# A change to a kernel

A Trainium2 kernel in Tile for eight cores. Each change is traced through the code before it is run; then its result is given, and at the end why.

## The inputs

From the reference program:

~~~python
D_MODEL = 1024
BATCH = 1
SEQ = 512
DEPTH = 2
GRID_W = 64
NA_HEADS = 8
NA_HEAD_DIM = 64
NA_WIDTH = NA_HEADS * NA_HEAD_DIM
NA_ROWS = 8
NA_COLS = 16
Q_BLOCK_COLS = 16
KEY_BAND_COLS = Q_BLOCK_COLS + NA_COLS
N_COL_BLOCKS = GRID_W // Q_BLOCK_COLS
F_GROUPS = 4
F_GROUP_DIM = 128
F_WIDTH = F_GROUPS * F_GROUP_DIM
IN_COLS = 3 * NA_WIDTH + F_WIDTH + 2 * D_MODEL
D_FF = 2816
RMS_EPS = 1e-6
kernel_name = "hybrid_na_fnet_macaron_encoder"
_drawn_inputs = setup_float32
def setup_float32(seed: int = 0) -> dict:
    key = jax.random.key(0)
    ks = jax.random.split(key, 20)
    L, D, F = DEPTH, D_MODEL, D_FF
    def w(k, shape, fan_in, mult=1.0):
        return jax.random.normal(k, shape, jnp.float32) * (mult * fan_in ** -0.5)
    def gain(k, shape):
        return 1.0 + 0.05 * jax.random.normal(k, shape, jnp.float32)
    return {
        "x": jax.random.normal(ks[0], (BATCH, SEQ, D), jnp.float32),
        "ffn1_norm": gain(ks[1], (L, D)),
        "ffn1_w_in": w(ks[2], (L, D, 2 * F), D),
        "ffn1_w_out": w(ks[3], (L, F, D), F),
        "mix_norm": gain(ks[4], (L, D)),
        "mix_w_in": w(ks[5], (L, D, IN_COLS), D),
        "mix_gate_bias": 0.1 * jax.random.normal(ks[6], (L, 2, D), jnp.float32),
        "na_rpb": 0.5 * jax.random.normal(ks[7], (L, NA_HEADS, 2 * NA_ROWS - 1, 2 * NA_COLS - 1), jnp.float32),
        "na_w_out": w(ks[8], (L, NA_WIDTH, D), NA_WIDTH),
        "f_w_out": w(ks[9], (L, F_WIDTH, D), F_WIDTH),
        "mix_w_o": w(ks[10], (L, D, D), D),
        "ffn2_norm": gain(ks[11], (L, D)),
        "ffn2_w_in": w(ks[12], (L, D, 2 * F), D),
        "ffn2_w_out": w(ks[13], (L, F, D), F),
        "final_norm": gain(ks[14], (D,)),
    }
def setup_float32(seed=0):
    import zlib
    import numpy as np
    out = dict(_drawn_inputs(seed))
    spreads = {}
    factors = {'mix_gate_bias': 2.792}
    for name, (base, spread) in spreads.items():
        noise = np.random.default_rng([zlib.crc32(name.encode()), seed]).standard_normal(out[name].shape)
        drawn = base * np.exp(spread * noise) if base else spread * noise
        out[name] = __import__('jax').numpy.asarray(drawn.astype(out[name].dtype))
    for name, factor in factors.items():
        out[name] = (out[name] * factor).astype(out[name].dtype)
    return out
def setup_inputs():
    return {k: jnp.asarray(v).astype(jnp.bfloat16) for k, v in setup_float32(0).items()}
~~~

## The kernel

This version passes the check below.

~~~python
import numpy as np
import ml_dtypes
from concourse import mybir
from concourse import bass
ALU = mybir.AluOpType
ACT = mybir.ActivationFunctionType
AX = mybir.AxisListType
BF = mybir.dt.bfloat16
F32 = mybir.dt.float32
F32R = mybir.dt.float32r
G8 = [list(range(8))]
NT, D, DFF, FS = 512, 1024, 2816, 352
EPS = 1e-6
def input_shard_spec():
    ax = ("core_a", "core_b", "hbm")
    col = (None, None, ax)
    return {
        "mix_norm": (None, ax),
        "ffn2_norm": (None, ax),
        "final_norm": (ax,),
        "mix_gate_bias": col,
        "na_rpb": (None, ax, None, None),
        "na_w_out": col,
        "f_w_out": col,
        "mix_w_o": col,
    }
def _consts():
    bf = ml_dtypes.bfloat16
    s = np.arange(NT)
    t = (s % 8) * 64 + s // 8
    ang = 2.0 * np.pi * ((t[:, None] * t[None, :]) % NT) / NT
    ct = (np.cos(ang) / np.sqrt(512.0)).reshape(4, 128, NT).transpose(1, 0, 2)
    st = (np.sin(ang) / np.sqrt(512.0)).reshape(4, 128, NT).transpose(1, 0, 2)
    dft = np.concatenate([ct, st], axis=1)
    e = np.arange(128)
    ad = 2.0 * np.pi * ((e[:, None] * e[None, :]) % 128) / 128
    cd = np.cos(ad) / np.sqrt(128.0)
    sd = -np.sin(ad) / np.sqrt(128.0)
    dd = np.stack([np.concatenate([cd[:, 0:64], sd[:, 0:64]], 1), np.concatenate([cd[:, 64:], sd[:, 64:]], 1)], 1)
    ident = np.eye(128)
    anti = np.eye(128)[::-1]
    mask = np.zeros((128, 3, 32, 8))
    for pi, off in enumerate((0, -8, -16)):
        j = (0, 1, 3)[pi]
        for p in range(128):
            q = 127 - p
            qcol = 16 * j + q // 8
            kcol = qcol - q // 8 + off + np.arange(32)
            ws = min(max(qcol - 8, 0), 48)
            ok = (kcol >= ws) & (kcol < ws + 16)
            mask[p, pi] = np.where(ok, 0.0, -1e30)[:, None]
    kperm = np.r_[8:24, 0:8, 24:32]
    mask[:, 1] = mask[:, 1][:, kperm]
    small = np.concatenate(
        [ident, anti, dd.reshape(128, 256), mask.reshape(128, 768)], axis=1
    )
    return dft.astype(bf), small.astype(bf), ident.astype(np.float32)
def kernel(tc, ins, outs):
    nc = tc.nc
    dft_np, small_np, _ = _consts()
    dft_d = nc.inline_tensor(dft_np, name="c_dft")
    small_d = nc.inline_tensor(small_np, name="c_small")
    from contextlib import ExitStack
    with ExitStack() as es:
        wp = es.enter_context(tc.sbuf_pool(name="wp", bufs=1))
        rp = es.enter_context(tc.sbuf_pool(name="rp", bufs=1))
        sp = es.enter_context(tc.sbuf_pool(name="sp", bufs=2))
        ps = es.enter_context(tc.psum_pool(name="ps", bufs=1))
        dp = es.enter_context(tc.tile_pool(name="dp", bufs=1, space=bass.MemoryType.DRAM))
        def mmtile(shape, dt=F32, name="mm"):
            return ps.tile(shape, dt, name=name, tag="mm", bufs=3)
        def wotile(shape, dt=F32, name="wo"):
            return ps.tile(shape, dt, name=name, tag="wo", bufs=4)
        rowg = wp.tile([8, 128], BF, name="rowg")
        identt = wp.tile([128, 128], BF, name="ident")
        from concourse.masks import make_identity
        make_identity(nc, identt[:])
        ident = identt[:]
        xins = [rp.tile([128, 2, D], BF, name=f"xin{h}", tag=f"yr{h}") for h in range(2)]
        xv = ins["x"][0].rearrange("(r i c) f -> i c r f", r=8, i=4, c=16)
        nc.sync.dma_start(out=xins[0][:, 0, 0:512], in_=xv[0][:, :, 0:512])
        nc.scalar.dma_start(out=xins[0][:, 1, 0:512], in_=xv[1][:, :, 0:512])
        nc.sync.dma_start(out=xins[0][:, 0, 512:1024], in_=xv[0][:, :, 512:1024])
        nc.scalar.dma_start(out=rowg[:], in_=ins["ffn1_norm"][0].rearrange("(k p) -> k p", p=128))
        nc.scalar.dma_start(out=xins[0][:, 1, 512:1024], in_=xv[1][:, :, 512:1024])
        pid = nc.sync.partition_id()
        win, wr, wo01, wo2 = {}, {}, {}, {}
        queue = []
        def pump(us, anchor):
            while queue and us > 0:
                cost, f, _ = queue.pop(0)
                d = f()
                us -= cost
                tc.add_manual_dep(d.ins, anchor.ins.name, mybir.DependencyInfo(mybir.DependencyClass.Sync, mybir.DependencyReason.DATA), reason="pace")
        def q(dst, src, cost=1.0):
            queue.append((cost, lambda: nc.sync.dma_start(out=dst, in_=src()), dst.tensor.name))
        def need(ap):
            left = [n for _, _, n in queue]
            assert ap.tensor.name not in left, (ap.tensor.name, left)
        def load_win(key, l):
            src = ins[f"{key}_w_in"][l].rearrange("(k p) (h f) -> p k h f", p=128, h=2)
            w = wp.tile([128, 8, 2 * FS], BF, name=f"win_{key}_{l}", tag="win", bufs=3)
            win[key, l] = w
            for kk in range(2):
                ks = slice(4 * kk, 4 * kk + 4)
                q(w[:, ks, 0:FS], lambda ks=ks: src[:, ks, 0, bass.ds(pid * FS, FS)], 1.08)
            if (key, l) == ("ffn1", 0):
                for kk in range(2):
                    ks = slice(4 * kk, 4 * kk + 4)
                    q(w[:, ks, FS : 2 * FS], lambda ks=ks: src[:, ks, 1, bass.ds(pid * FS, FS)], 1.08)
                return
            q(w[:, :, 448:704], lambda: src[:, :, 1, bass.ds(pid * FS, 256)], 1.5)
            q(w[:, :, 384:448], lambda: src[:, :, 1, bass.ds(pid * FS + 256, 64)], 0.73)
            q(w[:, :, 352:384], lambda: src[:, :, 1, bass.ds(pid * FS + 320, 32)], 0.36)
        def load_wr(key, l):
            t = wp.tile([128, 3, D], BF, name=f"wr_{key}_{l}", tag="wr", bufs=3)
            wr[key, l] = t
            src = ins[f"{key}_w_out"][l]
            for m in range(2):
                q(t[:, m, :], lambda m=m: src[bass.ds(pid * FS + 128 * m, 128), :], 0.73)
            q(t[0:96, 2, :], lambda: src[bass.ds(pid * FS + 256, 96), :], 0.55)
        def load_wc(key, l):
            so = ins[f"{key}_w_out"][l].rearrange("(r d) f -> d r f", r=8)
            a = wp.tile([128, 8, 2, 128], BF, name=f"wo01_{key}_{l}")
            b = wp.tile([96, 8, 128], BF, name=f"wo2_{key}_{l}")
            for m in range(2):
                q(a[:, :, m, :], lambda m=m: so[128 * m : 128 * m + 128][:, :, bass.ds(pid * 128, 128)], 1.46)
            q(b[:], lambda: so[256:352][:, :, bass.ds(pid * 128, 128)], 1.1)
            wo01[key, l], wo2[key, l] = a, b
        wvu, wqk, wg, naw, wf, wo = {}, {}, {}, {}, {}, {}
        dft = wp.tile([128, 8, NT], BF, name="dft")
        def load_mix(l):
            src = ins["mix_w_in"][l].rearrange("(k p) n -> p k n", p=128)
            vu = wp.tile([128, 8, 128], BF, name=f"wvu{l}")
            qk = wp.tile([128, 8, 128], BF, name=f"wqk{l}")
            g = wp.tile([128, 8, 2, 128], BF, name=f"wg{l}")
            for dst, off in ((qk[:, :, 0:64], 0), (qk[:, :, 64:128], 512), (vu[:, :, 0:64], 1024), (vu[:, :, 64:128], 1536)):
                q(dst, lambda off=off: src[:, :, off : off + 512][:, :, bass.ds(pid * 64, 64)], 0.73)
                if l == 0 and off > 0:
                    load_small2(off // 512 - 1)
            for s in range(2):
                q(g[:, :, s, :], lambda s=s: src[:, :, 2048 + 1024 * s : 3072 + 1024 * s][:, :, bass.ds(pid * 128, 128)], 1.46)
                if l == 0:
                    load_raw(0, 2 * s, 2 * s + 2)
            if l == 0:
                q(small[:], lambda: small_d[:, 128:1280], 0.9)
            f = wp.tile([128, 4, 128], BF, name=f"wf{l}")
            q(f[:], lambda: ins["f_w_out"][l].rearrange("(g e) f -> e g f", e=128), 0.73)
            na = wp.tile([128, 8, 128], BF, name=f"naw{l}")
            q(na[0:64], lambda: ins["na_w_out"][l].rearrange("(r d) f -> d r f", r=8), 0.73)
            if l == 0:
                load_raw(0, 4, 8)
            if l == 0:
                for s in range(4):
                    q(dft[:, 2 * s : 2 * s + 2, :], lambda s=s: dft_d[:, 2 * s : 2 * s + 2, :], 0.75)
            o = wp.tile([128, 8, 128], BF, name=f"wo{l}")
            q(o[:], lambda: ins["mix_w_o"][l].rearrange("(k p) f -> p k f", p=128), 1.46)
            wvu[l], wqk[l], wg[l], naw[l], wf[l], wo[l] = vu, qk, g, na, f, o
        biasm = {}
        gfb = wp.tile([128, 128], BF, name="gfb")
        cols = wp.tile([128, 9], F32, name="cols")
        colq = wp.tile([128, 9], F32, name="colq")
        hb = wp.tile([128, 4], F32, name="hb")
        identf = wp.tile([128, 128], F32, name="identf")
        small = wp.tile([128, 1152], BF, name="small")
        anti = small[:, 0:128]
        dd = small[:, 128:384].rearrange("p (h m) -> p h m", h=2)
        mask = small[:, 384:1152].rearrange("p (a c u) -> p a c u", a=3, u=8)
        rows = wp.tile([9, 128], BF, name="rows")
        raws = [rp.tile([128, 8, 48], BF, name=f"raw{l}") for l in range(2)]
        scr = dp.tile([1, 1024], BF, name="scr")
        xown = rp.tile([128, 4, 128], BF, name="xown", tag="ar02")
        def load_small():
            q(rows[0:2, :], lambda: ins["mix_norm"][:, :], 0.2)
            q(rows[2:4, :], lambda: ins["ffn2_norm"][:, :], 0.2)
            q(rows[4:8, :], lambda: ins["mix_gate_bias"].rearrange("l g f -> (l g) f"), 0.2)
            q(rows[8:9, :], lambda: ins["ffn1_norm"][1:2, bass.ds(pid * 128, 128)], 0.2)
        def load_small2(i):
            rflat = ins["na_rpb"].rearrange("l o a b -> o (l a b)")
            lo, n = ((16, 930), (0, 16), (946, 78))[i]
            q(scr[0:1, lo : lo + n], lambda: rflat[:, 0:n], 0.2)
        def load_raw(l, lo=0, hi=8):
            base = scr[0:1, :]
            for r in range(lo, hi):
                q(raws[l][r:128:8, :, :], lambda r=r: bass.AP(base.tensor, base.offset + l * 465 + r * 31, [[1, 16], [31, 8], [1, 48]]), 0.08)
        def prep_cols():
            need(rows[:])
            pcol = ps.tile([128, 9], BF, name="pcol", tag="st")
            nc.tensor.transpose(pcol[:], rows[:], ident[0:9, 0:9])
            nc.vector.tensor_copy(cols[:], pcol[:])
            nc.vector.tensor_scalar(out=hb[:], in0=cols[:, 4:8], scalar1=0.5, scalar2=None, op0=ALU.mult)
            nc.vector.tensor_scalar(out=colq[:, 0:2], in0=cols[:, 0:2], scalar1=0.5, scalar2=None, op0=ALU.mult)
            nc.vector.tensor_scalar(out=colq[:, 2:4], in0=cols[:, 2:4], scalar1=0.5, scalar2=None, op0=ALU.mult)
            nc.vector.tensor_scalar(out=colq[:, 8:9], in0=cols[:, 8:9], scalar1=0.5, scalar2=None, op0=ALU.mult)
        def prep_bias(l, pis=(0, 1, 2)):
            if 0 in pis:
                need(raws[l][:])
                need(small[:])
                biasm[l] = wp.tile([128, 3, 32, 8], BF, name=f"bm{l}")
            bm = biasm[l]
            for pi in pis:
                off = -8 * pi
                rv = raws[l][:, :, 16 + off : 48 + off].rearrange("p u k -> p k u")
                if pi == 1:
                    pieces = ((0, 16, rv[:, 8:24, :]), (16, 24, rv[:, 0:8, :]), (24, 32, rv[:, 24:32, :]))
                else:
                    pieces = ((0, 32, rv),)
                for lo, hi, v in pieces:
                    nc.vector.tensor_tensor(out=bm[:, pi, lo:hi, :], in0=v, in1=mask[:, pi, lo:hi, :], op=ALU.add)
        load_win("ffn1", 0)
        for _ in range(4):
            queue.pop(0)[1]()
        for i in (2, 3):
            nc.sync.dma_start(out=xins[1][:, i - 2, :], in_=xv[i])
        load_wr("ffn1", 0)
        for _ in range(3):
            queue.pop(0)[1]()
        xo = ins["x"][0].rearrange("(r i c) f -> i c r f", r=8, i=4, c=16)
        for i in range(4):
            q(xown[:, i, :], lambda i=i: xo[i][:, :, bass.ds(pid * 128, 128)], 0.4)
        load_small()
        for _ in range(8):
            queue.pop(0)[1]()
        load_mix(0)
        n0 = len(queue)
        load_win("ffn2", 0)
        load_wr("ffn2", 0)
        big = queue[n0:]
        del queue[n0:]
        load_raw(1)
        tiny = queue[n0:]
        del queue[n0:]
        wo_load = queue.pop()
        queue.append(big.pop(3))
        queue.append(tiny.pop(0))
        queue.append(wo_load)
        for i, e in enumerate(big):
            queue.append(e)
            if tiny:
                queue.append(tiny.pop(0))
        load_win("ffn1", 1)
        load_wr("ffn1", 1)
        load_mix(1)
        load_win("ffn2", 1)
        load_wc("ffn2", 1)
        q(gfb[:], lambda: ins["final_norm"][:].partition_broadcast(128), 0.3)
        onesc = wp.tile([128, 1], BF, name="onesc")
        nc.vector.memset(onesc[:], 1.0 / D)
        onesm = wp.tile([128, 128], F32R, name="onesm")
        nc.vector.memset(onesm[:].bitcast(F32), 1.0)
        mhalf = wp.tile([128, 2], F32, name="mhalf")
        nc.vector.memset(mhalf[:], -0.5)
        warm = wp.tile([128, 1], F32, name="warm")
        nc.scalar.activation(warm[:], onesc[:], ACT.Silu)
        class Rx:
            pass
        def rx_tiles():
            r = Rx()
            r.x = [rp.tile([128, 8, 256], BF, name=f"xr{h}", tag=f"xr{h}", bufs=2) for h in range(2)]
            r.s = [rp.tile([128, 8, 2], F32, name=f"sr{h}", tag=f"sr{h}", bufs=2) for h in range(2)]
            r.ss = [None, None]
            r.outs = [t[:] for t in r.x + r.s]
            return r
        def send(cc, sem, dst, src):
            inc = cc.remote_dma_broadcast_einops(dst, src, remote_sem=sem, repeat="R p f -> S p R f")
            cc.wait_inc(sem, inc, acquire=[dst])
        xT = wp.tile([128, NT], F32, name="xT")
        def xhalf(h):
            return xT[:, h * 256 : h * 256 + 256]
        def prescale(h, g):
            xg = sp.tile([128, 256], F32, name="xg")
            nc.scalar.activation(xg[:], xhalf(h), ACT.Copy, scale=cols[:, g : g + 1])
            return xg
        def emit_x(cc, sems, rx, h, g, po, xg, fac):
            np_ = len(sems) - 1
            w = 256 // np_
            for j in range(np_):
                js = slice(j * w, j * w + w)
                xs = sp.tile([128, w], BF, name="xs", tag="xs", bufs=3)
                nc.vector.scalar_tensor_tensor(out=xs[:], in0=po[j % len(po)][:, (j // len(po)) * w : (j // len(po)) * w + w], scalar=colq[:, g : g + 1], in1=xg[:, js], op0=ALU.mult, op1=ALU.add)
                send(cc, sems[j], rx.x[h][:, :, js], xs[:])
            xh = xhalf(h)
            pw_ = 256 // len(po)
            for j in range(len(po)):
                xj = xh[:, j * pw_ : j * pw_ + pw_]
                nc.vector.scalar_tensor_tensor(out=xj, in0=po[j][:, 0:pw_], scalar=fac, in1=xj, op0=ALU.mult, op1=ALU.add)
            sq = sp.tile([128, 256], BF, name="sq")
            nc.scalar.activation(sq[:], xh, ACT.Square)
            def stats():
                pst = ps.tile([128, 2], F32, name="pst", tag="st")
                for i in range(2):
                    nc.tensor.matmul(pst[:, i : i + 1], sq[:, i * 128 : i * 128 + 128], onesc[:], start=True, stop=True)
                sts = sp.tile([128, 2], F32, name="sts")
                nc.vector.tensor_scalar(out=sts[:], in0=pst[:], scalar1=EPS / 8, scalar2=None, op0=ALU.add)
                send(cc, sems[-1], rx.s[h][:], sts[:])
            return stats
        def rstd_cols(sview):
            ss = sp.tile([128, 2], F32, name="ss")
            nc.vector.tensor_reduce(out=ss[:], in_=sview.rearrange("p r i -> p i r"), axis=AX.X, op=ALU.add)
            return pow_cols(ss)
        def pow_cols(ss):
            rs = sp.tile([128, 2], F32, name="rs", bufs=4)
            nc.gpsimd.tensor_tensor(out=rs[:], in0=ss[:], in1=mhalf[:], op=ALU.pow)
            return rs
        def keep_warm(n):
            scratch = ps.tile([128, 256], F32, name="scratch", tag="st")
            for i in range(n):
                nc.tensor.matmul(scratch[:], ident, dft[:, i % 8, 0:256], start=True, stop=True)
            sink = sp.tile([128, 1], F32, name="sink")
            nc.vector.tensor_copy(sink[:], scratch[:, 0:1])
        class Rstd:
            def __init__(self, rx, h):
                self.rs = pow_cols(rx.ss[h]) if rx.ss[h] is not None else rstd_cols(rx.s[h][:])
                self.dg = sp.tile([128, 2, 128], F32R, name="dg")
                for i in range(2):
                    nc.vector.tensor_scalar(out=self.dg[:, i, :], in0=identf[:], scalar1=self.rs[:, i : i + 1], scalar2=None, op0=ALU.mult)
            def bcast(self):
                prb = ps.tile([128, 256], F32, name="prb", tag="st")
                nc.tensor.matmul(prb[:], onesm[:], self.dg[:].rearrange("p i f -> p (i f)"), start=True, stop=True)
                self.rb = sp.tile([128, 256], F32, name="rb", bufs=4)
                nc.scalar.copy(self.rb[:], prb[:])
        class Gated:
            def __init__(self, rx, w, h, bufs=6, packed=True):
                self.rx, self.w, self.h, self.pg, self.bufs = rx, w, h, {}, bufs
                self.R = None
                self.packed = packed
                self.od = (0, 2, 1) if packed else (0, 1, 2)
                self.a = [None] * 3
            def mm(self, m, s, t=0, nt=1):
                if m not in self.pg:
                    need(self.w[:])
                    self.pg[m] = mmtile([128, 384 if m == 2 and self.packed else 512], name="pg")
                pg, w, x = self.pg[m], self.w, self.rx.x[self.h]
                for k in range(8):
                    st, sp_ = k == 0, k == 7
                    if not self.packed:
                        M = 128 if m < 2 else 96
                        mm = nc.tensor.matmul(pg[0:M, 256 * s : 256 * s + 256], w[:, k, FS * s + m * 128 : FS * s + m * 128 + M], x[:, k, :], start=st, stop=sp_)
                    elif m < 2 or s == 0:
                        c = 256 if m == 2 else m * 128 + 448 * s
                        n = 256 // nt
                        mm = nc.tensor.matmul(pg[:, 256 * s + n * t : 256 * s + n * t + n], w[:, k, c : c + 128], x[:, k, n * t : n * t + n], start=st, stop=sp_)
                    else:
                        for t in range(2):
                            mm = nc.tensor.matmul(pg[64 * t : 64 * t + 64, 256:384], w[:, k, 384:448], x[:, k, 128 * t : 128 * t + 128], start=st, stop=sp_)
                return mm
            def evac(self, m):
                M = 128 if m < 2 else 96
                rb, pg = self.R.rb, self.pg[m]
                t12 = sp.tile([128, 2, 256], BF, name="t12")
                if m < 2 or not self.packed:
                    nc.vector.tensor_tensor(out=t12[0:M], in0=pg[0:M].rearrange("p (s t) -> p s t", s=2), in1=rb[0:M].unsqueeze(1).to_broadcast([M, 2, 256]), op=ALU.mult)
                else:
                    nc.vector.tensor_tensor(out=t12[0:96, 0, :], in0=pg[0:96, 0:256], in1=rb[0:96, :], op=ALU.mult)
                    nc.vector.tensor_tensor(out=t12[64:96, 1, :], in0=pg[96:128, 0:256], in1=rb[96:128, :], op=ALU.mult)
                    nc.vector.tensor_tensor(out=t12[0:64, 1, 0:128], in0=pg[0:64, 256:384], in1=rb[0:64, 0:128], op=ALU.mult)
                    nc.vector.tensor_tensor(out=t12[0:64, 1, 128:256], in0=pg[64:128, 256:384], in1=rb[64:128, 128:256], op=ALU.mult)
                sl = sp.tile([128, 256], BF, name="sl")
                nc.scalar.activation(sl[0:M], t12[0:M, 0, :], ACT.Silu)
                a = sp.tile([128, 256], BF, name="a", bufs=self.bufs)
                nc.vector.tensor_tensor(out=a[0:M], in0=sl[0:M], in1=t12[0:M, 1, :], op=ALU.mult)
                self.a[m] = a
        def wout_send(cc, sem, wrt, G, brt, hook=None):
            need(wrt[:])
            pw = [wotile([128, 2, 256], name="pw") for _ in range(4)]
            for n, m in enumerate(G.od):
                M = 128 if m < 2 else 96
                if n == 1 and hook is not None:
                    hook()
                for s8 in range(8):
                    mm = nc.tensor.matmul(pw[s8 // 2][:, s8 % 2, :], wrt[0:M, m, s8 * 128 : s8 * 128 + 128], G.a[m][0:M], start=(n == 0 and s8 % 2 == 0), stop=(n == 2), skip_group_check=True)
            bs = sp.tile([128, 8, 256], BF, name="bs")
            for b in range(4):
                if b % 2 == 1:
                    nc.scalar.copy(bs[:, 2 * b : 2 * b + 2, :], pw[b][:])
                else:
                    nc.vector.tensor_copy(bs[:, 2 * b : 2 * b + 2, :], pw[b][:])
            inc = cc.remote_dma_broadcast_einops(brt[:], bs[:], remote_sem=sem, rearrange="R p S f -> S p R f")
            cc.wait_inc(sem, inc, acquire=[brt[:]])
            return mm
        def preadd(brt):
            pre = sp.tile([128, 4, 256], BF, name="pre", bufs=1)
            nc.vector.tensor_tensor(out=pre[:], in0=brt[:, 0:4, :], in1=brt[:, 4:8, :], op=ALU.add)
            return pre
        def vsum(pre):
            s2 = sp.tile([128, 2, 256], BF, name="s2", bufs=1)
            nc.vector.tensor_tensor(out=s2[:], in0=pre[:, 0:2, :], in1=pre[:, 2:4, :], op=ALU.add)
            s1 = sp.tile([128, 256], F32, name="s1", bufs=1)
            nc.vector.tensor_tensor(out=s1[:], in0=s2[:, 0, :], in1=s2[:, 1, :], op=ALU.add)
            return s1
        def presum(pre, np_=1, alloc=wotile):
            w = 256 // np_
            po = [alloc([128, w], name="po") for j in range(np_)]
            for j in range(np_):
                for r in range(4):
                    nc.tensor.matmul(po[j][:], ident, pre[:, r, j * w : j * w + w], start=(r == 0), stop=(r == 3))
            return po
        def ffn_head(key, l, rx, pb=(2.2, 1.1), split=1):
            G0 = Gated(rx, win[key, l], 0)
            def s0():
                G0.R = Rstd(rx, 0)
                for t in range(split):
                    G0.mm(0, 0, t, split)
                    mm = G0.mm(0, 1, t, split)
                pump(pb[0], mm)
            def s1():
                G0.mm(G0.od[1], 0)
                G0.R.bcast()
            def s2():
                G0.evac(0)
                G0.mm(G0.od[1], 1)
            def s3():
                G0.evac(G0.od[1])
                G0.mm(G0.od[2], 0)
                mm = G0.mm(G0.od[2], 1)
                G0.evac(G0.od[2])
                pump(pb[1], mm)
            return G0, [s0, s1, s2, s3]
        def ffn_rs(key, l, rx, head, g, nxt, pb=(2.2, 1.1), mid=None, split=1):
            G0, stages = head
            for st in stages:
                st()
            wrt = wr[key, l]
            nrx = rx_tiles()
            br = [rp.tile([128, 8, 256], BF, name=f"br{h}", tag=f"fr{h}") for h in range(2)]
            with tc.collective(replica_groups=G8, sems=7, shared_outs=[t[:] for t in br] + nrx.outs) as cc:
                mm = wout_send(cc, cc.sems[0], wrt, G0, br[0])
                if mid is not None:
                    mid()
                xg = prescale(0, g)
                G1 = Gated(rx, win[key, l], 1, packed=(key, l) != ("ffn1", 0))
                G1.R = Rstd(rx, 1)
                G1.mm(0, 0)
                mm = G1.mm(0, 1)
                pump(pb[0], mm)
                _, mb, mc = G1.od
                G1.mm(mb, 0)
                G1.R.bcast()
                pre = preadd(br[0])
                G1.evac(0)
                G1.mm(mb, 1)
                po = presum(pre)
                ws = emit_x(cc, cc.sems[2:4], nrx, 0, g, po, xg, 0.5)
                G1.evac(mb)
                G1.mm(mc, 0)
                mm = G1.mm(mc, 1)
                G1.evac(mc)
                pump(pb[1], mm)
                wout_send(cc, cc.sems[1], wrt, G1, br[1], ws)
                xg = prescale(1, g)
                H = nxt(nrx)
                st = H[1]
                st[0]()
                st[1]()
                pre = preadd(br[1])
                st[2]()
                po = presum(pre, split)
                stats = emit_x(cc, cc.sems[4 : 5 + split], nrx, 1, g, po, xg, 0.5)
                st[3]()
                for f in st[4:5]:
                    f()
                stats()
                for f in st[5:]:
                    f()
                H[1][:] = []
            return nrx, H
        ARTAG = (("fr0", "fr1", "ar02"), ("yr0", "yr1", "ar12"))
        def ffn_last(key, l, rx, head):
            w, a01, a2 = win[key, l], wo01[key, l], wo2[key, l]
            ar = [[rp.tile([128 if m < 2 else 96, 8, 256], BF, name=f"ar{h}{m}", tag=ARTAG[h][m]) for m in range(3)] for h in range(2)]
            pieces = ((0, (0,)), (0, (1,)), (1, (0,)), (1, (1,)))
            wst = [rp.tile([128, 8, len(ii)], F32, name=f"wst{n}") for n, (_, ii) in enumerate(pieces)]
            wide = [rp.tile([128, 8, 128], BF, name=f"wide{n}", tag=("xr0", "xr1", "or1", "wide3")[n], bufs=(2, 2, 1, 1)[n]) for n in range(4)]
            with tc.collective(replica_groups=G8, sems=14, shared_outs=[t[:] for hh in ar for t in hh] + [t[:] for t in wide + wst]) as cc:
                for h in range(2):
                    G0 = head[0] if h == 0 else Gated(rx, w, h)
                    def fin(m):
                        G0.evac(m)
                        M = 128 if m < 2 else 96
                        send(cc, cc.sems[h * 3 + m], ar[h][m][:], G0.a[m][0:M])
                    if h == 1:
                        G0.R = R1
                        G0.mm(0, 0)
                        mm = G0.mm(0, 1)
                        pump(1.2, mm)
                    if h == 1:
                        G0.R.bcast()
                    _, mb, mc = G0.od
                    G0.mm(mb, 0)
                    if h == 0:
                        G0.R.bcast()
                    fin(0)
                    if h == 0:
                        R1 = Rstd(rx, 1)
                    G0.mm(mb, 1)
                    fin(mb)
                    G0.mm(mc, 0)
                    mm = G0.mm(mc, 1)
                    fin(mc)
                    pump(1.2, mm)
                xtok = rp.tile([128, 4, 128], F32, name="xtok", tag="or0")
                pxt = mmtile([128, 4, 128], name="pxt")
                for i in range(4):
                    nc.tensor.transpose(pxt[:, i, :], xT[:, i * 128 : i * 128 + 128], identf[:])
                nc.scalar.copy(xtok[:], pxt[:])
                rs = [None] * 4
                def piece(n, prev=None):
                    h, ii = pieces[n]
                    ni = len(ii)
                    po = mmtile([128, ni, 128], name="pot")
                    for i in ii:
                        for m in (0, 2, 1):
                            for r in range(8):
                                wt = a01[:, r, m, :] if m < 2 else a2[:, r, :]
                                nc.tensor.matmul(po[:, i - ii[0], :], ar[h][m][:, r, i * 128 : i * 128 + 128], wt, start=(m == 0 and r == 0), stop=(m == 1 and r == 7))
                    xn = sp.tile([128, ni, 128], F32, name="xn")
                    q0 = 2 * h + ii[0]
                    nc.vector.scalar_tensor_tensor(out=xn[:], in0=po[:], scalar=0.5, in1=xtok[:, q0 : q0 + ni, :], op0=ALU.mult, op1=ALU.add)
                    pay = sp.tile([128, ni, 128], BF, name="pay")
                    pss = sp.tile([128, ni], F32, name="pss")
                    junk = sp.tile([128, 128], F32, name="junk")
                    for i in range(ni):
                        nc.scalar.activation(junk[:], xn[:, i, :], ACT.Square, scale=1.0 / 32.0, accum_out=pss[:, i : i + 1])
                    nc.vector.tensor_tensor(out=pay[:], in0=xn[:], in1=gfb[:].unsqueeze(1).to_broadcast([128, ni, 128]), op=ALU.mult)
                    if prev is not None:
                        rstd_piece(prev)
                    pst = sp.tile([128, ni], F32, name="sts")
                    nc.vector.tensor_scalar(out=pst[:], in0=pss[:], scalar1=EPS / 8, scalar2=None, op0=ALU.add)
                    def sends():
                        send(cc, cc.sems[10 + n], wst[n][:], pst[:])
                        send(cc, cc.sems[6 + n], wide[n][:], pay[:].rearrange("p i f -> p (i f)"))
                    return sends
                def rstd_piece(n):
                    ni = len(pieces[n][1])
                    ss = sp.tile([128, ni], F32, name="ss")
                    nc.vector.tensor_reduce(out=ss[:], in_=wst[n][:].rearrange("p r i -> p i r"), axis=AX.X, op=ALU.add)
                    rs[n] = sp.tile([128, ni], F32, name="rs", bufs=4)
                    nc.gpsimd.tensor_tensor(out=rs[n][:], in0=ss[:], in1=mhalf[:, 0:ni], op=ALU.pow)
                def out_q(n, i):
                    final(2 * pieces[n][0] + pieces[n][1][i], wide[n][:, :, i * 128 : i * 128 + 128], rs[n][:, i : i + 1])
                piece(0)()
                piece(1, 0)()
                out_q(0, 0)
                piece(2, 1)()
                piece(3, 2)()
                out_q(1, 0)
                out_q(2, 0)
                rstd_piece(3)
                out_q(3, 0)
        def final(q4, src, rcol):
            ov = outs[0][0].rearrange("(r i c) f -> i c r f", r=8, i=4, c=16)
            o = sp.tile([128, 8, 128], BF, name="o", tag="o" if q4 < 2 else "bs")
            nc.vector.tensor_scalar(out=o[:, 0:6], in0=src[:, 0:6], scalar1=rcol, scalar2=None, op0=ALU.mult)
            nc.scalar.activation(o[:, 6:8], src[:, 6:8], ACT.Copy, scale=rcol)
            nc.sync.dma_start(out=ov[q4], in_=o[:].rearrange("p r f -> p (r f)"))
        KB = (0, 64, 192, 256)
        PAT = (0, 1, 1, 2)
        class Mix:
            pass
        def mix_proj(l, rx, M, h):
            xh = rx.x[h]
            hs = slice(h * 256, h * 256 + 256)
            box = {}
            def s0():
                need(wqk[l][:])
                need(wvu[l][:])
                box["R"] = R = Rstd(rx, h)
                M.rs[h] = R.rs
                pqk = box["pqk"] = mmtile([128, 256], name="pqk")
                pvu = box["pvu"] = mmtile([128, 2, 128], name="pvu")
                nt = 2 if h == 1 else 1
                n = 256 // nt
                for t in range(nt):
                    for k in range(8):
                        mm = nc.tensor.matmul(pqk[:, n * t : n * t + n], wqk[l][:, k, :], xh[:, k, n * t : n * t + n], start=(k == 0), stop=(k == 7))
                    if h == 1 and t == 0 and l == 1:
                        pump(4.4, mm)
                    for i in range(t * 2 // nt, (t + 1) * 2 // nt):
                        for k in range(8):
                            mm = nc.tensor.matmul(pvu[:, i, :], xh[:, k, i * 128 : i * 128 + 128], wvu[l][:, k, :], start=(k == 0), stop=(k == 7))
                if h == 0:
                    pump(1.0 if l else 0.8, mm)
            def s1():
                pass
            def s2():
                need(wg[l][:])
                pg = box["pg"] = mmtile([128, 2, 256], name="pga")
                if h == 1:
                    box["R"].bcast()
                for k in range(8):
                    nc.tensor.matmul(pg[:, 0, :], wg[l][:, k, 0, :], xh[:, k, :], start=(k == 0), stop=(k == 7))
                if h == 0:
                    box["R"].bcast()
            def gmm1(lo=0, hi=8):
                for k in range(lo, hi):
                    nc.tensor.matmul(box["pg"][:, 1, :], wg[l][:, k, 1, :], xh[:, k, :], start=(k == 0), stop=(k == 7))
            def s3():
                rb, rs, pqk, pvu = box["R"].rb, box["R"].rs, box["pqk"], box["pvu"]
                if h == 0:
                    gmm1()
                nc.vector.scalar_tensor_tensor(out=M.qT[:, hs], in0=pqk[0:64, :], scalar=0.125, in1=rb[0:64, :], op0=ALU.mult, op1=ALU.mult)
                nc.vector.tensor_tensor(out=M.kT[:, hs], in0=pqk[64:128, :], in1=rb[64:128, :], op=ALU.mult)
                for i in range(2):
                    nc.scalar.activation(M.vu[:, 2 * h + i, :], pvu[:, i, :], ACT.Copy, scale=rs[:, i : i + 1])
            def gates():
                rb, pg = box["R"].rb, box["pg"]
                zg = sp.tile([128, 2, 256], BF, name="zg", bufs=1)
                nc.vector.tensor_tensor(out=zg[:], in0=pg[:], in1=rb[:].unsqueeze(1).to_broadcast([128, 2, 256]), op=ALU.mult)
                for s in range(2):
                    nc.scalar.activation(M.thg[h][:, s, :], zg[:, s, :], ACT.Tanh, scale=0.5, bias=hb[:, 2 * l + s : 2 * l + s + 1])
            return [s0, s1, s2, s3], gates, gmm1
        def mix_head(l, rx):
            M = Mix()
            M.vu = sp.tile([128, 4, 128], BF, name="vu", bufs=1)
            M.vx = sp.tile([128, 2, 64], BF, name="vx", bufs=1)
            M.qT = sp.tile([64, NT], BF, name="qT", bufs=1)
            M.kT = sp.tile([64, NT], BF, name="kT", bufs=1)
            M.thg = [sp.tile([128, 2, 256], BF, name=f"thg{h}", bufs=1) for h in range(2)]
            M.rs = [None, None]
            M.pS = [None, None]
            st, gates, _ = mix_proj(l, rx, M, 0)
            M.gates0 = gates
            M.G = wp.tile([128, 8, 128], BF, name=f"G{l}")
            def g_mm():
                need(wf[l][:])
                for hf in range(2):
                    pG = wotile([128, 4, 128], name="pG")
                    for r4 in range(4):
                        r = hf * 4 + r4
                        nc.tensor.matmul(pG[:, r4, :], dd[:, r % 2, :], wf[l][:, r // 2, :], start=True, stop=True)
                    nc.scalar.copy(M.G[:, hf * 4 : hf * 4 + 4, :], pG[:])
            def filler():
                for h in range(2):
                    M.pS[h] = wotile([128, 2, 256], name="pS")
                    for jl in range(2):
                        j = 2 * h + jl
                        mm = nc.tensor.matmul(M.pS[h][:, jl, :], anti, biasm[l][:, PAT[j], :, :].rearrange("p c u -> p (c u)"), start=(jl == 0), stop=False, skip_group_check=True)
                        if j == 0 and l == 0:
                            pump(5.2, mm)
            def filler2():
                gates()
                need(naw[l][:])
                nc.vector.tensor_copy(naw[l][64:128], naw[l][0:64])
                nc.scalar.activation(warm[:], onesc[:], ACT.Exp)
            s2 = st[2]
            def s2g():
                s2()
                g_mm()
                if l == 0:
                    prep_bias(0, (0, 1))
            s3 = st[3]
            def s3b():
                if l == 0:
                    prep_bias(0, (2,))
                s3()
            st[2], st[3] = s2g, s3b
            st.append(filler)
            st.append(filler2)
            return M, st
        def mixer(l, rx, head, g, nxt):
            M, st = head
            for s in st:
                s()
            vu, vx, qT, kT, thg, G = M.vu, M.vx, M.qT, M.kT, M.thg, M.G
            fr = [rp.tile([128, 8, 256], BF, name=f"fr{h}", tag=f"fr{h}") for h in range(2)]
            orr = [rp.tile([128, 8, 128], BF, name=f"or{h}", tag=f"or{h}") for h in range(2)]
            yr = [rp.tile([128, 8, 256], BF, name=f"yr{h}", tag=f"yr{h}") for h in range(2)]
            nrx = rx_tiles()
            with tc.collective(replica_groups=G8, sems=13, shared_outs=[t[:] for t in fr + orr + yr] + nrx.outs) as cc:
                st1, gates1, gmm1 = mix_proj(l, rx, M, 1)
                pS = M.pS
                for s in st1:
                    s()
                for dst, src in ((vx[0:64, 0, :], vu[64:128, 0, 0:64]), (vx[64:128, 0, :], vu[0:64, 2, 0:64]), (vx[0:64, 1, :], vu[64:128, 1, 0:64]), (vx[64:128, 1, :], vu[0:64, 3, 0:64])):
                    nc.vector.tensor_copy(dst, src)
                def scores(h):
                    for jl in range(2):
                        j = 2 * h + jl
                        qj = qT[:, j * 128 : j * 128 + 128]
                        kj = kT[:, KB[j] : KB[j] + 256]
                        if j in (0, 3):
                            nc.tensor.matmul(pS[h][:, jl, :], qj, kj, start=False, stop=True, skip_group_check=True)
                        else:
                            nc.tensor.matmul(pS[h][:, jl, 0:128], qj, kj[:, 64:192], start=False, stop=False, skip_group_check=True)
                            nc.tensor.matmul(pS[h][:, jl, 128:256].rearrange("p (a b) -> p a b", a=2), qj, kj.rearrange("p (a b) -> p a b", b=64)[:, 0:4:3, :], start=False, stop=True, skip_group_check=True)
                scores(0)
                scores(1)
                need(dft[:])
                pf = wotile([128, NT], name="pf")
                for i in range(4):
                    for s in range(2):
                        mm = nc.tensor.matmul(pf[64 * s : 64 * s + 64, :], vu[:, i, 64:128], dft[:, 4 * s + i, :], start=(i == 0), stop=(i == 3))
                gmm1(0, 5)
                nmx, P, rsum, Pn = [None, None], [None, None], [None, None], [None, None]
                fs = [sp.tile([128, 256], BF, name="fs") for _ in range(2)]
                def exps(h):
                    P[h] = sp.tile([128, 2, 256], BF, name="P")
                    rsum[h] = sp.tile([128, 2], F32, name="rsum")
                    for jl in range(2):
                        nc.scalar.activation(P[h][:, jl, :], pS[h][:, jl, :], ACT.Exp, bias=nmx[h][:, jl : jl + 1], accum_out=rsum[h][:, jl : jl + 1])
                for h in range(2):
                    nmx[h] = sp.tile([128, 2], F32, name="nmx")
                    nc.vector.tensor_reduce(out=nmx[h][:], in_=pS[h][:], axis=AX.X, op=ALU.max, negate=True)
                    if h == 0:
                        exps(0)
                    else:
                        for i in range(2):
                            if i == 0:
                                nc.vector.tensor_copy(fs[i][:], pf[:, 256 * i : 256 * i + 256])
                            else:
                                nc.scalar.copy(fs[i][:], pf[:, 256 * i : 256 * i + 256])
                            send(cc, cc.sems[i], fr[i][:], fs[i][:])
                exps(1)
                vt = [[vu[:, 0, 0:64], vu[:, 1, 0:64]], [vu[:, 1, 0:64], vx[:, 0, :]], [vu[:, 2, 0:64], vx[:, 1, :]], [vu[:, 2, 0:64], vu[:, 3, 0:64]]]
                PT = [None, None]
                def norm_T(h):
                    rinv = sp.tile([128, 2], F32, name="rinv")
                    nc.vector.reciprocal(rinv[:], rsum[h][:])
                    Pn = sp.tile([128, 2, 256], BF, name="Pn")
                    for jl in range(2):
                        nc.vector.tensor_scalar(out=Pn[:, jl, :], in0=P[h][:, jl, :], scalar1=rinv[:, jl : jl + 1], scalar2=None, op0=ALU.mult)
                    pT = wotile([128, 2, 2, 128], BF, name="pT")
                    for jl in range(2):
                        for c in range(2):
                            nc.tensor.transpose(pT[:, jl, c, :], Pn[:, jl, c * 128 : c * 128 + 128], ident)
                    PT[h] = sp.tile([128, 2, 2, 128], BF, name="PT")
                    nc.vector.tensor_copy(PT[h][:], pT[:])
                def pv(h):
                    poo = wotile([128, 128], name="poo")
                    for c in range(2):
                        for jl in range(2):
                            mm = nc.tensor.matmul(poo[64 * jl : 64 * jl + 64, :], vt[2 * h + jl][c], PT[h][:, jl, c, :], start=(c == 0), stop=(c == 1))
                    os_ = sp.tile([128, 128], BF, name="os")
                    if h == 1 and l == 0:
                        pump(0.4, mm)
                    nc.scalar.copy(os_[:], poo[:])
                    send(cc, cc.sems[2 + h], orr[h][:], os_[:])
                y1 = [None, None]
                def yf(h, part):
                    if part == 0:
                        pyf[h] = mmtile([128, 256], name="pyf")
                    for r in range(4 * part, 4 * part + 4):
                        nc.tensor.matmul(pyf[h][:], G[:, r, :], fr[h][:, r, :], start=(r == 0), stop=(r == 7))
                    if part == 1 and h == 0:
                        yf_out(h)
                def yf_out(h):
                    y1[h] = sp.tile([128, 256], BF, name="y1")
                    nc.vector.scalar_tensor_tensor(out=y1[h][:], in0=thg[h][:, 1, :], scalar=1.0, in1=pyf[h][:], op0=ALU.add, op1=ALU.mult)
                def ya(h):
                    pya = [wotile([128, 128], name=f"pya{jl}") for jl in range(2)]
                    for r in range(8):
                        for jl in range(2):
                            nc.tensor.matmul(pya[jl][:], naw[l][64 * jl : 64 * jl + 64, r, :], orr[h][64 * jl : 64 * jl + 64, r, :], start=(r == 0), stop=(r == 7))
                    y2 = sp.tile([128, 256], BF, name="y2")
                    y = sp.tile([128, 256], BF, name="y")
                    for jl in range(2):
                        js = slice(jl * 128, jl * 128 + 128)
                        nc.vector.scalar_tensor_tensor(out=y2[:, js], in0=thg[h][:, 0, js], scalar=1.0, in1=pya[jl][:], op0=ALU.add, op1=ALU.mult)
                        nc.vector.tensor_tensor(out=y[:, js], in0=y1[h][:, js], in1=y2[:, js], op=ALU.add)
                        send(cc, cc.sems[4 + 2 * h + jl], yr[h][:, :, js], y[:, js])
                norm_T(0)
                gmm1(5, 8)
                pv(0)
                pyf = [None, None]
                yf(0, 0)
                norm_T(1)
                yf(0, 1)
                pv(1)
                gates1()
                xg = [prescale(h, g) for h in range(2)]
                nc.scalar.activation(warm[:], onesc[:], ACT.Silu)
                yf(1, 0)
                ya(0)
                yf(1, 1)
                yf_out(1)
                ya(1)
                keep_warm(6)
                for h in range(2):
                    need(wo[l][:])
                    pw = [wotile([128, 128 if h == 0 else 256], name="pwo") for _ in range(2 - h)]
                    w = 128
                    for j in range(256 // w):
                        for r in range(8):
                            mm = nc.tensor.matmul(pw[j][:] if h == 0 else pw[0][:, j * w : j * w + w], wo[l][:, r, :], yr[h][:, r, j * w : j * w + w], start=(r == 0), stop=(r == 7))
                    if h == 1:
                        stats()
                    stats = emit_x(cc, (cc.sems[8:11] if h == 0 else cc.sems[11:13]), nrx, h, g, pw, xg[h], 0.5)
                pump(3.3, mm)
                H = nxt(nrx)
                H[1].pop(0)()
                stats()
            return nrx, H
        ET = mybir.EngineType
        es.enter_context(tc.manual_schedule(engines={ET.PE, ET.Activation, ET.DVE, ET.Pool}))
        rx = rx_tiles()
        gc = wp.tile([128, 8], F32, name="gc")
        nc.vector.tensor_copy(identf[:], ident)
        pgc = ps.tile([128, 8], BF, name="pgc", tag="st")
        def x_in(h):
            pts = []
            for kk in range(4):
                pt = wotile([128, 2, 256], BF, name="pt")
                for k2 in range(2):
                    for i in range(2):
                        nc.tensor.transpose(pt[:, k2, i * 128 : i * 128 + 128], xins[h][:, i, (2 * kk + k2) * 128 : (2 * kk + k2) * 128 + 128], ident)
                pts.append(pt)
                if h == 0 and kk == 0:
                    nc.tensor.transpose(pgc[:], rowg[:], ident[0:8, 0:8])
                    nc.vector.tensor_copy(gc[:], pgc[:])
                for k2 in range(2):
                    k = 2 * kk + k2
                    if kk % 2 == 0:
                        nc.vector.tensor_scalar(out=rx.x[h][:, k, :], in0=pt[:, k2, :], scalar1=gc[:, k : k + 1], scalar2=None, op0=ALU.mult)
                    else:
                        nc.scalar.activation(rx.x[h][:, k, :], pt[:, k2, :], ACT.Copy, scale=gc[:, k : k + 1])
        def x_sq(h):
            ss = sp.tile([128, 2], F32, name="ss0")
            junk = sp.tile([128, D], BF, name="junk0", tag="bs")
            nc.scalar.activation(junk[:], xins[h][:, 0, :], ACT.Square, scale=1.0 / 32.0, accum_out=ss[:, 0:1])
            junk = sp.tile([128, D], BF, name="junk1", tag="bs")
            nc.vector.scalar_tensor_tensor(out=junk[:], in0=xins[h][:, 1, :], scalar=1.0 / D, in1=xins[h][:, 1, :], op0=ALU.mult, op1=ALU.mult, accum_out=ss[:, 1:2])
            se = sp.tile([128, 2], F32, name="se0")
            nc.vector.tensor_scalar(out=se[:], in0=ss[:], scalar1=EPS, scalar2=None, op0=ALU.add)
            rx.ss[h] = se
        def x_own():
            need(xown[:])
            px = wotile([128, 4, 128], BF, name="px")
            for i in range(4):
                nc.tensor.transpose(px[:, i, :], xown[:, i, :], ident)
            nc.scalar.copy(xT[:], px[:].rearrange("p i f -> p (i f)"))
        x_in(0)
        x_sq(0)
        G0 = Gated(rx, win["ffn1", 0], 0, packed=False)
        G0.R = Rstd(rx, 0)
        G0.mm(0, 0)
        mm = G0.mm(1, 0)
        pump(2.9, mm)
        G0.mm(0, 1)
        G0.R.bcast()
        G0.evac(0)
        mm = G0.mm(1, 1)
        G0.evac(1)
        pump(2.9, mm)
        x_in(1)
        G0.mm(2, 0)
        mm = G0.mm(2, 1)
        G0.evac(2)
        x_sq(1)
        rx, H = ffn_rs("ffn1", 0, rx, (G0, []), 0, lambda r: mix_head(0, r), pb=(4.0, 0.6), mid=lambda: (x_own(), prep_cols()), split=2)
        rx, H = mixer(0, rx, H, 2, lambda r: ffn_head("ffn2", 0, r, split=2))
        rx, H = ffn_rs("ffn2", 0, rx, H, 8, lambda r: ffn_head("ffn1", 1, r))
        prep_bias(1)
        rx, H = ffn_rs("ffn1", 1, rx, H, 1, lambda r: mix_head(1, r), split=2)
        rx, H = mixer(1, rx, H, 3, lambda r: ffn_head("ffn2", 1, r, split=2))
        ffn_last("ffn2", 1, rx, H)
~~~

## The check

Each version is built for the chip and then run in the instruction-level simulator with its race detector on. The run must end, and the outputs must be finite and agree with the reference within bounds. A version can fail by a data race, a semaphore race, a deadlock, NaN or inf, wrong values, a read of memory that it has not written, or a refusal by the build. The simulator fills memory that was never written with NaN and refuses most reads of bytes that still belong to an earlier tile. Tile gives a tile its slot at its first write; tiles of one tag take their slots in the order in which the code first writes them, while other ready work may be reordered; a deadlock over slots is found when the kernel is built.

## Change 1, to the kernel above

~~~diff
--- before.py
+++ after.py
@@ -800,8 +800,10 @@
             pts = []
             for kk in range(4):
                 pt = wotile([128, 2, 256], BF, name="pt")
-                for k2 in range(2):
-                    for i in range(2):
+                for k2, i in ((0, 0), (1, 0), (0, 1), (1, 1)):
+                    if h == 0 and kk == 0 and k2 == 0 and i == 1:
+                        warm_up(2)
+                    if True:
                         nc.tensor.transpose(pt[:, k2, i * 128 : i * 128 + 128], xins[h][:, i, (2 * kk + k2) * 128 : (2 * kk + k2) * 128 + 128], ident)
                 pts.append(pt)
                 if h == 0 and kk == 0:
@@ -828,7 +830,16 @@
             for i in range(4):
                 nc.tensor.transpose(px[:, i, :], xown[:, i, :], ident)
             nc.scalar.copy(xT[:], px[:].rearrange("p i f -> p (i f)"))
+        wz = sp.tile([128, 256], BF, name="wz", bufs=1)
+        nc.vector.memset(wz[:], 0.0)
+        pz = ps.tile([128, 256], F32, name="pz", tag="st")
+        def warm_up(n):
+            for _ in range(n):
+                nc.tensor.matmul(pz[:], wz[:, 0:128], wz[:], start=True, stop=True)
+        warm_up(9)
         x_in(0)
+        zsink = sp.tile([128, 1], F32, name="zsink", bufs=1)
+        nc.vector.tensor_copy(zsink[:], pz[:, 0:1])
         x_sq(0)
         G0 = Gated(rx, win["ffn1", 0], 0, packed=False)
         G0.R = Rstd(rx, 0)
~~~

### Trace

1. The diff, hunk by hunk.
 - Hunk 1, `x_in`: the two inner loops over `k2` and `i` become one loop over (0,0), (1,0), (0,1), (1,1). At `h == 0`, `kk == 0`, `(k2, i) == (0, 1)` it calls `warm_up(2)`. It touches the `pt` tiles (tag "wo") and, through `warm_up`, `pz`.
 - Hunk 2a: new `wz`, [128, 256] BF from `sp`, bufs=1, zeroed by a VectorE memset.
 - Hunk 2b: new `pz`, [128, 256] F32 from `ps`, tag "st". `warm_up(n)` issues n matmuls of `wz` into it. `warm_up(9)` stands before `x_in(0)`.
 - Hunk 2c: new `zsink`, [128, 1] F32, written from `pz[:, 0:1]` by a VectorE copy after `x_in(0)` and before `x_sq(0)`.

2. Hunk 1, the loop order. For each `kk` the same four (k2, i) pairs are visited once, so all four 128-column pieces of `pt` are still written: columns 0-127 and 128-255 of each `k2`. The readers `pt[:, k2, :]` stand after the loop. Does i = 0 coming first read anything too early? Each transpose reads `xins[h][:, i, ...]`, whose loads are tracked as dependencies; the new order merely needs `xins[0][:, 1, ...]` later. A transpose writes its input dtype, and `pt` is BF like `xins`. No two open accumulation groups exist here, as a transpose of 2-byte elements never accumulates. The reorder is harmless.

3. The name `warm_up` is used inside `x_in`, which is defined above it. It is a local of `kernel`, bound before the call `x_in(0)`, so the closure finds it. For `h == 1` the condition is false. At `kk` = 1, 2 and 3 it is false too. So the total is 9 + 2 = 11 matmuls into `pz`.

4. Operands of the new instructions. `wz[:, 0:128]` is a [128, 128] BF stationary operand, and `wz[:]` is a [128, 256] BF moving operand. The output is 256 fp32 columns, 1 KiB, inside one 2 KiB bank. Each matmul has `start=True, stop=True`, so each overwrites. The memset writes all of `wz` before the first read. `zsink` reads one PSUM column on VectorE into SBUF, which that engine may do. SBUF growth is about half a KiB per partition for `wz` plus a small slot for `zsink`; the growth is small and the total is not formed here.

5. Banks of the pool. `ps` is `tc.psum_pool(name="ps", bufs=1)`. Tag "mm" asks for bufs=3, tag "wo" for bufs=4, and tag "st" gives no bufs, hence one slot. That is 3 + 4 + 1 = 8 banks, the whole of PSUM's eight banks per partition as the Trainium skill's PSUM page gives them. `pz` adds no ninth bank, because it shares "st". It does mean that at any time a single "st" tile is live.

6. Who else uses "st" near the start? `pgc = ps.tile([128, 8], BF, name="pgc", tag="st")` is called before `pz`. The slot goes to a tile at its first write, though. First writes in code order are:
 - `pz`, by the first matmul of `warm_up(9)`;
 - `pgc`, by `nc.tensor.transpose(pgc[:], rowg[:], ident[0:8, 0:8])` inside `x_in(0)` at `kk == 0`;
 - `prb`, later, in `G0.R.bcast()`.
 So `pz` takes the only slot first, although `pgc` was declared earlier.

7. When is `pz` released? Its release depends on all its accessors. They are the 9 matmuls, the 2 matmuls at `kk == 0`, and `nc.vector.tensor_copy(zsink[:], pz[:, 0:1])`. The last of these is traced after the whole of `x_in(0)`. The transpose into `pgc` therefore has to wait for the `zsink` copy on VectorE.

8. Question: can the `zsink` copy run before the `pgc` transpose? Its data inputs are the 11 matmuls only, and they precede the `pgc` transpose on TensorE, so by data alone it could. The order of the VectorE stream decides. The code enters `tc.manual_schedule(engines={ET.PE, ET.Activation, ET.DVE, ET.Pool})` above `rx = rx_tiles()`, so PE and DVE are among the engines whose order is the hand-written one. The body of `manual_schedule` is not printed; it is read here as its name and engine set say, with each engine's instructions kept in code order.

9. VectorE's order from there: the `identf` copy; memset of `wz`; then in `x_in(0)` at `kk == 0`, `nc.vector.tensor_copy(gc[:], pgc[:])`; the two `tensor_scalar` of `kk == 0`, which need `gc`; the two of `kk == 2`; and only then the `zsink` copy. The Trainium skill's TensorE page calls VectorE's queue strict FIFO, so the hardware does not pull the `zsink` copy forward either.

10. The trace by hand.
 - TensorE: 9 matmuls into `pz`, transposes (0,0) and (1,0) into the first `pt`, 2 matmuls into `pz`, transposes (0,1) and (1,1), then the `pgc` transpose, which waits for the "st" slot.
 - VectorE: memset of `wz`, the `identf` copy earlier, then the `gc` copy, which waits for the `pgc` transpose.
 - The slot waits for the `zsink` copy, which stands behind the `gc` copy on VectorE.
 The chain is `pgc` transpose → release of `pz` → `zsink` copy → `gc` copy → `pgc` transpose. It is a cycle, with no edge depending on timing.

11. Could another line break the cycle? A second "st" slot would, but no "st" tile passes `bufs`. The other "st" users show what one slot asks for: `pcol` is copied to `cols` straight after its transpose, `prb` is copied by `nc.scalar.copy(self.rb[:], prb[:])` straight after its matmul, `pst` is read by `sts` next, and `scratch` by `sink` at the end of `keep_warm`. In each, the last reader comes before the next "st" write. `pz` alone has its reader on the far side of another "st" tile's write and read.

12. Remaining places. The `need` checks and the `pump` budgets are untouched: `pump` is anchored on matmuls after `G0.mm(1, 0)`. No semaphore or collective is altered. Bank collisions between `pz` and `pgc` do not arise, as the slot rule keeps them apart in time. The zeros in `pz` feed only `zsink`, which nothing reads, so no value in the output would change.

13. Weighing. The operands, names, space and transpose order hold. The "st" slot cycle is met on every schedule that keeps VectorE's code order, and a deadlock over slots is found when the kernel is built. The one residual doubt is whether `manual_schedule` would let the ready `zsink` copy overtake the `gc` copy; the printed call speaks against that. The forecast is a deadlock over the single "st" slot between `pz` and `pgc`, reported before any simulation.

Verdict before the run: it deadlocks (chance of passing: 5 in 100).

### Result

The version deadlocked.

~~~text
concourse.bass_interp.DeadlockException: Deadlock detected!
Tile pgc_190 (needed by I-210, InstMatmult from kernel.py::810) is waiting for a slot of tag 'st' of pool 'ps' (bufs=1); all of that tag's slots are held by pz_193.
If the tiles on a line above must be live at the same time, raise bufs= for their tag or give some of them another tag.
Core 0, ins I-211, InstTensorCopy from kernel.py::811 deadlocked waiting for instruction I-210, InstMatmult from kernel.py::810 to complete in instruction I-211
Core 0, ins I-212, InstTensorScalarPtr from kernel.py::815 deadlocked waiting for instruction I-211, InstTensorCopy from kernel.py::811 to complete in instruction I-212
Core 0, ins I-213, InstTensorScalarPtr from kernel.py::815 deadlocked waiting for instruction I-211, InstTensorCopy from kernel.py::811 to complete in instruction I-213
Core 0, ins I-213, InstTensorScalarPtr from kernel.py::815 deadlocked waiting for instruction I-212, InstTensorScalarPtr from kernel.py::815 to start in instruction I-213
Core 0, ins I-215, InstMatmult from kernel.py::807 deadlocked waiting for instruction I-210, InstMatmult from kernel.py::810 to start in instruction I-215
Core 0, ins I-216, InstMatmult from kernel.py::807 deadlocked waiting for instruction I-215, InstMatmult from kernel.py::807 to start in instruction I-216
Core 0, ins I-217, InstMatmult from kernel.py::807 deadlocked waiting for instruction I-215, InstMatmult from kernel.py::807 to start in instruction I-217
Core 0, ins I-218, InstMatmult from kernel.py::807 deadlocked waiting for instruction I-217, InstMatmult 
~~~

## Trying a fix

Step 10's cycle: `pgc_190` (I-210, line 810) waits for the one 'st' slot held by `pz_193`; the `gc` copy I-211 waits for I-210 and blocks the later `zsink` copy. The repair needs `pz`'s last read before `pgc`'s first write; PSUM has no spare bank.

~~~diff
--- before.py
+++ after.py
@@ -808,4 +808,6 @@
                 pts.append(pt)
                 if h == 0 and kk == 0:
+                    zsink = sp.tile([128, 1], F32, name="zsink", bufs=1)
+                    nc.vector.tensor_copy(zsink[:], pz[:, 0:1])
                     nc.tensor.transpose(pgc[:], rowg[:], ident[0:8, 0:8])
                     nc.vector.tensor_copy(gc[:], pgc[:])
@@ -839,6 +841,4 @@
         warm_up(9)
         x_in(0)
-        zsink = sp.tile([128, 1], F32, name="zsink", bufs=1)
-        nc.vector.tensor_copy(zsink[:], pz[:, 0:1])
         x_sq(0)
         G0 = Gated(rx, win["ffn1", 0], 0, packed=False)
~~~

The `zsink` copy now stands ahead of the `gc` copy on VectorE and needs only the 11 matmuls, all ahead of the `pgc` transpose on TensorE. `pz` therefore frees its slot, and `pgc` frees it for `prb` after the `gc` copy. No tile is added beyond the change's own. The residual risk is SBUF space: a rough total near 210,000 bytes per partition lies close to the usable limit, but `wz` adds only 512 bytes. A pass is expected. Chance of passing: 93 in 100.

The patched version passed the check.

The run confirms that the early read ends the cycle; the patched version was not run on a chip. The patch cures the fault and keeps the 11 matmuls. The `pgc` transpose and TensorE's work behind it now wait for a VectorE read, which the version before the change did not ask for. "PSUM has no spare bank" holds for a second "st" slot, but the three "mm" slots are unused then. The pass shows that SBUF sufficed, not the estimate near 210,000 bytes.

## Why change 1 failed

A tile takes its slot at its first write, which the check states, and the slot is freed only after all accessors of its tile, which is Tile's release rule. With one slot and an in-order VectorE, `pz` must be read before work that needs `pgc`. Before the change `pgc` was the only early "st" tile, read at once by the `gc` copy, and `prb` came after it.

On a chip. The build stops while the instructions are being ordered, so no program exists and nothing reaches a chip.

The trace in hindsight. The forecast of the trace was right. Step 7 decided it, with step 6 for the first-write order and steps 8 and 9 for VectorE's order.

One slip beside the cause: step 12 says `pump` is anchored "on matmuls after `G0.mm(1, 0)`". The first anchor is the last matmul of that call itself, `mm = G0.mm(1, 0)`.

Steps 8 and 9 rested on the unprinted body of `manual_schedule`. The message's wait of I-215 for I-210 "to start", two instructions that share no tile, supports code order under `manual_schedule`, there on TensorE. The deadlock settles the doubt left in step 13: had the `zsink` copy overtaken the `gc` copy, `pz` would have been released. The patched version fits this: with `pz` still in tag "st" and only the place of its read changed, it passes.

The recounts hold: 3 + 4 + 1 = 8 slots, 9 + 2 = 11 matmuls, 512 bytes for `wz`.

To carry over. When a new tile joins a one-slot tag under a manual schedule, list the tag's tiles by first write and check that no accessor of a tile waits for the next tile's first write, whether through its data or by standing behind work on an in-order engine that needs the next tile. Placing a tile's last accessor before the next tile's first write in the code is a simple way to meet this.
